# Deeper load and preparation lookahead in the ordered feed-forward step pipeline

A Trainium2 kernel in Tile, reviewed for correctness before it was run.

## The reference

~~~python
import math
import jax, jax.numpy as jnp
from jax import lax
import numpy as np
D_MODEL = 1024
BATCH = 1
SEQ = 1024
DEPTH = 1
DEC_BATCH = 1
DEC_SEQ = 32
PAST_LEN = 128
CHUNK = 64
D_MIX = D_MODEL
CONV_DIM = D_MIX // 2
CONV_WIDTH = 3
N_HEADS = 8
HEAD_DIM = (D_MIX - CONV_DIM) // N_HEADS
N_KV_HEADS = 2
GROUP = N_HEADS // N_KV_HEADS
N_IDX_HEADS = 8
IDX_DIM = 64
TOPK_MAX = 256
N_BUCKETS = 32
REL_MAX_DIST = 128
D_FF = 4 * D_MODEL
Q_BLOCK = 128
ALPHA = (2 * DEPTH) ** 0.25
BETA = (8 * DEPTH) ** -0.25
LN_EPS = 1e-5
NEG = -1e30
SPLIT_SIZES = (CONV_DIM, CONV_DIM, CONV_DIM, N_HEADS * HEAD_DIM, N_KV_HEADS * HEAD_DIM,
               N_KV_HEADS * HEAD_DIM, N_IDX_HEADS * IDX_DIM, IDX_DIM, N_IDX_HEADS)
D_IN_PROJ = sum(SPLIT_SIZES)
kernel_name = "hybrid_conv_dsa_streaming_step"
def _split_points():
    pts, acc = [], 0
    for s in SPLIT_SIZES[:-1]:
        acc += s
        pts.append(acc)
    return pts
def _layernorm(x, g, b):
    xf = x.astype(jnp.float32)
    mu = jnp.mean(xf, axis=-1, keepdims=True)
    xc = xf - mu
    var = jnp.mean(xc * xc, axis=-1, keepdims=True)
    y = xc * lax.rsqrt(var + LN_EPS) * g.astype(jnp.float32) + b.astype(jnp.float32)
    return y.astype(x.dtype)
def _t5_bucket(rel):
    nb = N_BUCKETS // 2
    ret = (rel > 0).astype(jnp.int32) * nb
    n = jnp.abs(rel)
    max_exact = nb // 2
    nf = jnp.maximum(n, 1).astype(jnp.float32)
    large = max_exact + (jnp.log(nf / max_exact) / math.log(REL_MAX_DIST / max_exact)
                         * (nb - max_exact)).astype(jnp.int32)
    large = jnp.minimum(large, nb - 1)
    return ret + jnp.where(n < max_exact, n, large)
def _gather_rows(a, idx):
    return jax.vmap(lambda ab, ib: ab[ib])(a, idx)
def _sparse_attend(q, qi, wi, k, v, ki, q_pos, k_top, rel_bias):
    Bn, T = q.shape[0], q.shape[1]
    L = k.shape[1]
    f32 = jnp.float32
    s = jnp.einsum('btnd,bld->btnl', qi.astype(f32), ki.astype(f32)) * (IDX_DIM ** -0.5)
    score = jnp.einsum('btnl,btn->btl', jax.nn.relu(s), wi.astype(f32))
    limit = jnp.minimum((q_pos // CHUNK + 1) * CHUNK, L)
    admissible = jnp.arange(L, dtype=jnp.int32)[None, :] < limit[:, None]
    score = jnp.where(admissible[None], score, -jnp.inf)
    _, idx = lax.top_k(score, k_top)
    valid = idx < limit[None, :, None]
    k_sel = _gather_rows(k, idx).astype(f32)
    v_sel = _gather_rows(v, idx).astype(f32)
    qg = q.reshape(Bn, T, N_KV_HEADS, GROUP, HEAD_DIM).astype(f32)
    logits = jnp.einsum('btgrd,btkgd->btgrk', qg, k_sel) * (HEAD_DIM ** -0.5)
    bucket = _t5_bucket(idx - q_pos[None, :, None])
    bias = rel_bias.astype(f32)[bucket]
    bias = bias.reshape(Bn, T, k_top, N_KV_HEADS, GROUP).transpose(0, 1, 3, 4, 2)
    logits = jnp.where(valid[:, :, None, None, :], logits + bias, NEG)
    p = jax.nn.softmax(logits, axis=-1)
    out = jnp.einsum('btgrk,btkgd->btgrd', p, v_sel)
    return out.reshape(Bn, T, N_HEADS * HEAD_DIM).astype(q.dtype)
def _attention(q, qi, wi, k, v, ki, q_pos, k_top, rel_bias):
    Bn, T = q.shape[0], q.shape[1]
    if T > Q_BLOCK and T % Q_BLOCK == 0:
        nb = T // Q_BLOCK
        def blk(a):
            return jnp.swapaxes(a.reshape((Bn, nb, Q_BLOCK) + a.shape[2:]), 0, 1)
        xs = (blk(q), blk(qi), blk(wi), q_pos.reshape(nb, Q_BLOCK))
        out = lax.map(lambda t: _sparse_attend(t[0], t[1], t[2], k, v, ki, t[3], k_top, rel_bias), xs)
        return jnp.swapaxes(out, 0, 1).reshape(Bn, T, N_HEADS * HEAD_DIM)
    return _sparse_attend(q, qi, wi, k, v, ki, q_pos, k_top, rel_bias)
def _layer(x, conv_prev, k_past, v_past, ki_past, pos0,
           w_in, conv_w, w_o, ln1_g, ln1_b, w_ff1, w_ff2, ln2_g, ln2_b, rel_bias):
    Bn, T, _ = x.shape
    proj = x @ w_in
    gb, gc, h, q, k, v, qi, ki, wi = jnp.split(proj, _split_points(), axis=-1)
    u = gc * h
    u_pad = jnp.concatenate([conv_prev.astype(u.dtype), u], axis=1)
    y = conv_w[0] * u_pad[:, 0:T]
    for j in range(1, CONV_WIDTH):
        y = y + conv_w[j] * u_pad[:, j:j + T]
    conv_out = gb * y
    new_conv = u_pad[:, -(CONV_WIDTH - 1):]
    q = q.reshape(Bn, T, N_HEADS, HEAD_DIM)
    k = k.reshape(Bn, T, N_KV_HEADS, HEAD_DIM)
    v = v.reshape(Bn, T, N_KV_HEADS, HEAD_DIM)
    qi = qi.reshape(Bn, T, N_IDX_HEADS, IDX_DIM)
    wi = wi * (N_IDX_HEADS ** -0.5)
    k_all = jnp.concatenate([k_past.astype(k.dtype), k], axis=1)
    v_all = jnp.concatenate([v_past.astype(v.dtype), v], axis=1)
    ki_all = jnp.concatenate([ki_past.astype(ki.dtype), ki], axis=1)
    L = k_all.shape[1]
    k_top = min(TOPK_MAX, L // 4)
    q_pos = pos0 + jnp.arange(T, dtype=jnp.int32)
    attn = _attention(q, qi, wi, k_all, v_all, ki_all, q_pos, k_top, rel_bias)
    mix = jnp.concatenate([conv_out, attn], axis=-1) @ w_o
    x = _layernorm(ALPHA * x + mix, ln1_g, ln1_b)
    hid = jax.nn.relu(x @ w_ff1)
    ff = (hid * hid) @ w_ff2
    x = _layernorm(ALPHA * x + ff, ln2_g, ln2_b)
    return x, k, v, ki, new_conv
def setup_inputs(seed: int = 0) -> dict:
    key = jax.random.key(seed)
    ks = jax.random.split(key, 20)
    f32 = jnp.float32
    nrm = lambda k, shape, s: jax.random.normal(k, shape, f32) * s
    return {
        "x_prompt": nrm(ks[0], (BATCH, SEQ, D_MODEL), 1.0),
        "x_sample": nrm(ks[1], (DEC_BATCH, DEC_SEQ, D_MODEL), 1.0),
        "cache_k": nrm(ks[2], (DEPTH, DEC_BATCH, PAST_LEN, N_KV_HEADS, HEAD_DIM), 1.0),
        "cache_v": nrm(ks[3], (DEPTH, DEC_BATCH, PAST_LEN, N_KV_HEADS, HEAD_DIM), 1.0),
        "cache_kidx": nrm(ks[4], (DEPTH, DEC_BATCH, PAST_LEN, IDX_DIM), 1.0),
        "state_conv": nrm(ks[5], (DEPTH, DEC_BATCH, CONV_WIDTH - 1, CONV_DIM), 1.0),
        "w_in": nrm(ks[6], (DEPTH, D_MODEL, D_IN_PROJ), D_MODEL ** -0.5),
        "conv_w": nrm(ks[7], (DEPTH, CONV_WIDTH, CONV_DIM), CONV_WIDTH ** -0.5),
        "w_o": nrm(ks[8], (DEPTH, D_MIX, D_MODEL), BETA * D_MIX ** -0.5),
        "ln1_g": 1.0 + nrm(ks[9], (DEPTH, D_MODEL), 0.02),
        "ln1_b": nrm(ks[10], (DEPTH, D_MODEL), 0.02),
        "w_ff1": nrm(ks[11], (DEPTH, D_MODEL, D_FF), D_MODEL ** -0.5),
        "w_ff2": nrm(ks[12], (DEPTH, D_FF, D_MODEL), BETA * D_FF ** -0.5),
        "ln2_g": 1.0 + nrm(ks[13], (DEPTH, D_MODEL), 0.02),
        "ln2_b": nrm(ks[14], (DEPTH, D_MODEL), 0.02),
        "rel_bias": nrm(ks[15], (N_BUCKETS, N_HEADS), 0.1),
    }
def reference(x_prompt, x_sample, cache_k, cache_v, cache_kidx, state_conv,
              w_in, conv_w, w_o, ln1_g, ln1_b, w_ff1, w_ff2, ln2_g, ln2_b, rel_bias):
    hp, hs = x_prompt, x_sample
    Bp = x_prompt.shape[0]
    pk, pv, pki, pc, sk, sv, ski, sc = [], [], [], [], [], [], [], []
    for l in range(DEPTH):
        lw = (w_in[l], conv_w[l], w_o[l], ln1_g[l], ln1_b[l], w_ff1[l], w_ff2[l], ln2_g[l], ln2_b[l], rel_bias)
        zero_conv = jnp.zeros((Bp, CONV_WIDTH - 1, CONV_DIM), hp.dtype)
        empty_kv = jnp.zeros((Bp, 0, N_KV_HEADS, HEAD_DIM), hp.dtype)
        empty_ki = jnp.zeros((Bp, 0, IDX_DIM), hp.dtype)
        hp, k_n, v_n, ki_n, c_n = _layer(hp, zero_conv, empty_kv, empty_kv, empty_ki, 0, *lw)
        pk.append(k_n); pv.append(v_n); pki.append(ki_n); pc.append(c_n)
        hs, k_n, v_n, ki_n, c_n = _layer(hs, state_conv[l], cache_k[l], cache_v[l], cache_kidx[l], PAST_LEN, *lw)
        sk.append(k_n); sv.append(v_n); ski.append(ki_n); sc.append(c_n)
    return (hp, hs, jnp.stack(pk), jnp.stack(pv), jnp.stack(pki), jnp.stack(pc),
            jnp.stack(sk), jnp.stack(sv), jnp.stack(ski), jnp.stack(sc))
_drawn_inputs = setup_inputs
def setup_inputs(seed=0):
    import zlib
    import numpy as np
    out = dict(_drawn_inputs(seed))
    spreads = {}
    factors = {'ln1_g': 2.73, 'ln1_b': 2.764, 'ln2_g': 2.748, 'ln2_b': 2.873, 'rel_bias': 8.0}
    for name, (base, spread) in spreads.items():
        noise = np.random.default_rng([zlib.crc32(name.encode()), seed]).standard_normal(out[name].shape)
        drawn = base * np.exp(spread * noise) if base else spread * noise
        out[name] = __import__('jax').numpy.asarray(drawn.astype(out[name].dtype))
    for name, factor in factors.items():
        out[name] = (out[name] * factor).astype(out[name].dtype)
    return out
~~~

## The kernel before

This version passed the check below.

Parts that the change does not touch are left out, as marked.

~~~python
import math
from contextlib import ExitStack
import numpy as np
import concourse.bass as bass
import concourse.tile as tile
from concourse import mybir
from concourse._compat import with_exitstack
F32 = mybir.dt.float32
F32R = mybir.dt.float32r
BF16 = mybir.dt.bfloat16
I32 = mybir.dt.int32
AF = mybir.ActivationFunctionType
OP = mybir.AluOpType
PSUM = bass.MemoryType.PSUM
DRAM = bass.MemoryType.DRAM
T, TP, TS, D = 1056, 1024, 32, 1024
KALL = 1184
CHUNKS = [(0, 384), (384, 384), (768, 288)]
H, Q = 528, 264
QUARTERS = [(792, Q), (528, Q), (264, Q), (0, Q)]
CLASSIC = (14, 30, 15, 31)
PAIRS = [(0, 1, 2, 3, 4), (5, 6, 7, 8, 9), (10, 11, 12, 13)]
IDX_CHUNKS = [(256, 384), (640, 416)]
Q_LO = 256
ALPHA = 2.0 ** 0.25
EPS = 1e-5
TB = 3
SB = 6
LB = 6
PB = 3
MMB, QKB, TRB, PVB = 1, 2, 3, 1
WB, RB = 3, 2
WB2, RB2 = 6, 4
XB, XR, AB, PB2 = 4, 4, 2, 5
NEGP = -(2.0 ** 100)
LOWEST = -(2.0 ** 126)
BIG = 2.0 ** 127
KP = 160
PLAN = (
# ... lines 40 to 49 left out
MID = tuple("w00 w01 w02 x20 w03 w04 l10 l11 l12 x10 w05 w06 w07 l00 f00 f10 f01 l01 f11 l02 x00 tt "
# ... lines 51 to 53 left out
E = mybir.EngineType
ORDERED = {E.DVE, E.Activation, E.Pool, E.PE, E.SP}
# ... lines 56 to 58 left out
def hybrid_layer(ctx, tc, xT, win, wkw, wo, w1, w2, ckT, cv, ckiT, scT, cw, lnp, rb, cst, oh,
                 yT, kT_o, vT_o, kiT_o, pc_o, sc_o):
    nc = tc.nc
    V, S, G, PE = nc.vector, nc.scalar, nc.gpsimd, nc.tensor
    consts = ctx.enter_context(tc.tile_pool(name="consts", bufs=1))
    dram = ctx.enter_context(tc.tile_pool(name="dram", bufs=1, space=DRAM))
    big = ctx.enter_context(tc.tile_pool(name="big", bufs=1))
    area = big.tile([128, 8 * T], F32R, name="area")
    small = ctx.enter_context(tc.tile_pool(name="small", bufs=3))
    early = ExitStack()
    wp = early.enter_context(tc.tile_pool(name="wp", side="right", bufs=WB))
    scr = early.enter_context(tc.tile_pool(name="scr", side="right", bufs=1))
    def new_whl():
        return wp.tile([128, 2, 512], F32R, name="whl")
    def new_wraw():
        return wp.tile([128, 512], F32, name="wraw", bufs=RB)
    phase1 = ExitStack()
    ph = phase1.enter_context(tc.tile_pool(name="ph", bufs=1))
    proj_phase = ExitStack()
    pa = proj_phase.enter_context(tc.tile_pool(name="pa", bufs=1))
    psum = proj_phase.enter_context(tc.tile_pool(name="psum", bufs=1, space=PSUM))
    def mm_ps():
        return psum.tile([128, 512], F32, name="mm", bufs=3)
    def qk_ps():
        return psum.tile([128, 512], F32, name="qk", bufs=4)
    def tr_ps():
        return psum.tile([128, 512], F32, name="tr", bufs=1)
# ... lines 86 to 103 left out
    def dense(ps, wh, wl, xh, xl, cols):
        K = len(xh)
# ... lines 106 to 112 left out
    def tmp(shape, name, dt=F32, bufs=TB):
        n = int(np.prod(shape[1:]))
        t = pa.tile([128, 1200], dt, name=name, tag="t", bufs=bufs)
# ... lines 116 to 119 left out
    def stg(shape, name, dt=F32):
        n = int(np.prod(shape[1:]))
        t = pa.tile([128, 384], dt, name=name, tag="g", bufs=SB)
# ... lines 123 to 126 left out
    def slot(shape, name, dt=F32R):
        n = int(np.prod(shape[1:]))
        t = pa.tile([128, T], dt, name=name, tag="s", bufs=8)
# ... lines 130 to 135 left out
    xt = [big.tile([128, 2, T], F32R, name=f"xh{i}", tag=f"big{i}") for i in range(4)]
# ... lines 137 to 149 left out
    cs = consts.tile([128, 384], F32, name="cs")
    nc.sync.dma_start(cs, cst)
    ident, anti, ones = cs[:, 0:128], cs[:, 128:256], cs[:, 256:384]
    lnw = consts.tile([128, 4, 8], F32, name="lnw")
    nc.scalar.dma_start(lnw, lnp)
    cwt = consts.tile([128, 4, 3], F32, name="cwt")
    nc.scalar.dma_start(cwt, cw)
    eps = consts.tile([128, 1], F32, name="eps")
    V.memset(eps, EPS)
    antir = consts.tile([128, 128], F32R, name="antir")
# ... lines 160 to 174 left out
    ckr = small.tile([64, 128], F32, name="ckr", bufs=1)
    nc.scalar.dma_start(ckr, ckiT)
    wi = consts.tile([128, 9, 8], F32, name="wi")
    def evac_kw(ps, c0, n):
# ... lines 179 to 181 left out
        for t in range(max(2, c0 // 128), (c0 + n + 127) // 128):
            R = 128 if t < 8 else 32
# ... lines 184 to 213 left out
    def scores(t):
        R, N, k0 = (128, (t + 1) * 128, KP) if t < 8 else (32, 160, 0)
        s = ph.tile([128, N], F32, name=f"s{t}")
# ... lines 217 to 236 left out
    rbt = small.tile([32, 8], F32, name="rbt", bufs=1)
# ... lines 238 to 242 left out
    far = small.tile([8, 1], F32, name="far", bufs=1)
# ... lines 244 to 246 left out
    vd = dram.tile([8, 384], F32, name="vd")
    nc.sync.dma_start(vd, vb)
    kh = [ph.tile([128, KALL], F32R, name=f"kh{g}") for g in range(2)]
    kl = [ph.tile([128, KALL], F32R, name=f"kl{g}") for g in range(2)]
# ... lines 251 to 267 left out
    vv = ph.tile([128, 10, 256], F32R, name="vv")
# ... lines 269 to 273 left out
    def evac_v(ps, c0, n):
# ... lines 275 to 277 left out
        for o in range(0, n, 128):
            R = min(128, n - o)
# ... lines 280 to 321 left out
    qd = dram.tile([8, 128, T], F32R, name="qd")
# ... lines 323 to 333 left out
    z = [big.tile([128, 2, T], F32, name=f"z{i}", tag=f"big{i}") for i in range(4)]
# ... lines 335 to 344 left out
    def topk(ts, on_act):
        nb = len(ts)
        cand = small.tile([128, nb], I32, name="cand")
        cnt = small.tile([128, nb], F32, name="cnt")
        v = small.tile([128, nb], I32, name="v")
        dims = [(score[t], score[t].shape[0], score[t].shape[1], 256 if t < 8 else 40) for t in ts]
        V.memset(cnt, 0.0)
        def junk(R, N):
            return scr.tile([128, 768], F32, name="junka" if on_act else "junk").bitcast(BF16)[:R, :N]
        def scratch(R, n, name):
            return scr.tile([128, 768], F32, name=name)[:R, :n]
# ... lines 356 to 375 left out
        if on_act:
            up = small.tile([128, 2, nb], F32, name="up", bufs=1)
# ... lines 378 to 387 left out
            x = small.tile([128, nb], I32, name="x", bufs=1)
# ... lines 389 to 391 left out
        for i, (s, R, N, k) in enumerate(dims):
            th = f32(cand[:R, i:i + 1])
            V.tensor_scalar(junk(R, N), s, th, -float(k), op0=OP.is_gt, op1=OP.add, accum_out=cnt[:R, i:i + 1])
            lim = small.tile([128, 1], F32, name="lim", bufs=1)
            V.tensor_scalar(lim[:R], cnt[:R, i:i + 1], -NEGP, None, op0=OP.mult)
            prev = 0.0
            for c, n in key_chunks(N):
# ... lines 399 to 402 left out
                if c + n < N:
                    carry = small.tile([128, 1], F32, name="carry", bufs=1)
# ... lines 405 to 412 left out
    pb = phase1.enter_context(tc.tile_pool(name="pb", reuse_waits="tile", bufs=1))
    psums = ExitStack()
    psum_m = psums.enter_context(tc.tile_pool(name="psum_m", reuse_waits="tile", bufs=MMB, space=PSUM))
    psum_b = phase1.enter_context(tc.tile_pool(name="psum_b", reuse_waits="tile", bufs=1, space=PSUM))
    def mm_ps():
        return psum_m.tile([128, 512], F32, name="mm_b")
    def st_ps():
        return psum_m.tile([128, 512], F32, name="st_b", bufs=1)
    def qk_ps():
        return psum_b.tile([128, 512], F32, name="qk_b", bufs=QKB)
    def tr_ps():
        return psum_b.tile([128, 512], F32, name="tr_b", bufs=TRB)
    qs_, ao_, done = {}, {}, {}
    def load_q(t, g):
        R = 128 if t < 8 else 32
        qs_[t, g] = pb.tile([128, 4, R], F32R, name="q", bufs=3)
        G.dma_start(qs_[t, g], qd[4 * g:4 * g + 4, :, t * 128:t * 128 + R].rearrange("h p t -> p h t"))
    def pv_ps():
        return psum_b.tile([128, 512], F32, name="pv_b", bufs=PVB)
    hh, hl = [], []
    for g in range(2):
        hh.append(pb.tile([128, 4, 256], F32R, name=f"hh{g}"))
        hl.append(pb.tile([128, 4, 256], F32R, name=f"hl{g}"))
        hr = pb.tile([128, 4, 256], F32, name="hr", tag="pt", bufs=PB)
# ... lines 437 to 441 left out
    edge = consts.tile([128, 256], F32, name="edge")
# ... lines 443 to 449 left out
    def att_softmax(t, g2):
# ... lines 451 to 458 left out
        mx = small.tile([128, 2, 2], F32, name="mx")
        ls = []
        for i in range(2):
            L = pb.tile([128, 1024], F32, name="L", tag="L", bufs=LB)[:R, :N]
# ... lines 463 to 477 left out
        nm = small.tile([128, 2], F32, name="nm")
# ... lines 479 to 483 left out
        sm = small.tile([128, 2], F32, name="sm")
        for h in range(2):
            S.activation(ls[h], ls[h], AF.Exp, bias=nm[:R, h:h + 1], accum_out=sm[:R, h:h + 1])
        rs = small.tile([128, 2], F32, name="rs")
# ... lines 488 to 491 left out
    def att_values(t, g2, ls):
        R = 128 if t < 8 else 32
        kts = list(range(t + 1)) if t < 8 else [8, 9]
        g, q0 = g2 // 2, t * 128
        if g2 == 0:
            ao_[t] = pb.tile([128, 4, 128], F32, name="ao")
        ao = ao_[t]
        pv = pv_ps()
        for i0 in range(0, len(kts), 2):
            pair = kts[i0:i0 + 2]
            ps = tr_ps()
            for i, kt in enumerate(pair):
                K = 128 if kt < 9 else 32
# ... lines 505 to 507 left out
            pt = pb.tile([128, 2, 512], F32R, name="pt", tag="pt", bufs=PB)
# ... lines 509 to 515 left out
            for i, kt in enumerate(pair):
                K = 128 if kt < 9 else 32
# ... lines 518 to 540 left out
    def wide(name, n):
        return scr.tile([128, 768], F32, name=name).rearrange("p (a b) -> p a b", a=2)[:, :, :n]
# ... lines 543 to 567 left out
    def ln_scale(c0, n, which, var):
        rstd = scr.tile([128, 384], F32, name="rstd")
# ... lines 570 to 577 left out
    def conv_job(d):
        w = load_w(wo[d][:, 0:512], 4, 128)
        w_o_conv(d, w, conv0_h, conv0_l, slice(0, 384), CHUNKS[0],
                 scr.tile([128, 768], F32, name="tie")[:, :384])
# ... lines 582 to 615 left out
    wp2 = ctx.enter_context(tc.tile_pool(name="wp2", reuse_waits="tile", bufs=1))
    ff1_pools = ExitStack()
    ff = ff1_pools.enter_context(tc.tile_pool(name="ff", reuse_waits="tile", bufs=1))
    psum2 = psums.enter_context(tc.tile_pool(name="psum2", reuse_waits="tile", bufs=6, space=PSUM))
    def new_whl():
        return wp2.tile([128, 2, 512], F32R, name="whl2", bufs=WB2)
    def new_wraw():
        return wp2.tile([128, H], F32, name="wraw2", bufs=RB2)
    def mm_ps():
        return psum2.tile([128, 512], F32, name="mm2")
    xf = {n: ff.tile([128, 2, 4, H], F32R, name=f"b{n}") for n in ("11", "21", "22", "12")}
    zd = dram.tile([8, 128, T], F32, name="zd")
    hd = dram.tile([14, 7, 128, H], F32, name="hd")
    he = dram.tile([4, 128, T], F32, name="he")
# ... lines 630 to 646 left out
    def ff1(e, w, chunk):
# ... lines 648 to 651 left out
        r = ff.tile([128, Q], F32, name="r", bufs=2)
# ... lines 653 to 656 left out
    def combine_x1():
        early.close()
        rp = ff1_pools.enter_context(tc.tile_pool(name="rp", side="right", reuse_waits="tile", bufs=1))
# ... lines 660 to 662 left out
        xf["t3"] = rp.tile([128, 2, 4, H], F32R, name="bt3")
        xf["t4"] = ff.tile([128, 2, 4, H], F32R, name="bt4", tag="b12")
# ... lines 665 to 683 left out
    acc_pool = ctx.enter_context(tc.tile_pool(name="acc", reuse_waits="tile", bufs=4, space=PSUM))
    def new_acc():
        return acc_pool.tile([128, 2, 512], F32, name="acc")[:, :, :Q]
# ... lines 687 to 703 left out
    rings = [big.tile([128, 4, H], F32, name=f"ring{i}", tag=f"big{i}") for i in range(4)]
    aw = right[0]
    def ff1_steps(p):
# ... lines 707 to 709 left out
        def load(name):
            def f():
                j, o = (16 * (name[0] == "2") + p, 512 * (name[1] == "2"))
                A[name] = aw.tile([128, 512], F32, name=f"a{name}", bufs=AB)
# ... lines 714 to 757 left out
        def e4(d):
# ... lines 759 to 762 left out
            nc.sync.dma_start(hd[p, 6], T4)
        steps = [
            step(["11"], lambda: A["11"], "a", "11", e1),
            step(["21", "22"], s2, "b", "t2", e6),
# ... lines 767 to 772 left out
        if p == 0:
            steps.insert(1, steps.pop(4))
        return steps
    FORM = {"11": 0, "21": 1, "22": 2, "t1": 3, "t2": 4, "t3": 5, "t4": 6}
    pools, U, z = [], [], []
    def open_f2():
        ff1_pools.close()
        f2 = ctx.enter_context(tc.tile_pool(name="f2", reuse_waits="tile", bufs=1))
        pools.append(f2)
        z.extend(big.tile([128, 2, T], F32, name=f"zz{i}", tag=f"big{i}") for i in range(4))
# ... lines 783 to 788 left out
    def hidden_raw():
        return pools[0].tile([128, H], F32, name="xraw2", bufs=XR)
    def keep(accs, ci, first):
        for d in range(4):
            if ci == 0 and first:
                U.append(pools[0].tile([128, H], F32, name=f"u{d}"))
# ... lines 795 to 812 left out
    def ff2_chunk(ci, pairs):
        A, n1, n2, accs = {}, {}, {}, {}
        def load_a(name, p):
            def f():
                t = pools[0].tile([128, 512], F32, name=f"w{name}", bufs=PB2)
                nc.sync.dma_start(t, w2[16 * (name[1] == "2") + p, :, 512 * (name[0] == "2"):][:, :512])
                A[name, p] = t
            return f
        def new_n(name):
            return pools[0].tile([128, 512], F32, name=name, bufs=PB2)
        def form_s2(p):
            n1[p], n2[p] = new_n("n1"), new_n("n2")
            V.tensor_tensor(n1[p], A["21", p], A["22", p], op=OP.add)
            V.tensor_tensor(n2[p], n1[p], A["11", p], op=OP.subtract)
            return n2[p]
        def product(loads, form, to, xn, post):
            first = to.islower()
            to = to.lower()
            out = []
            for i, p in enumerate(pairs):
                got = {}
                def load_x(p=p, got=got):
                    got["x"] = hidden_raw()
                    nc.sync.dma_start(got["x"], hd[p, FORM[xn]])
                def prep(p=p, got=got):
                    got["w"] = split_w(form(p))
                    hl = pools[0].tile([128, 2, H], F32R, name="xhl", bufs=XB)
                    split(got["x"], hl[:, 0], hl[:, 1], lo_eng=V)
                    got["x"] = hl
                def mm(i=i, got=got):
                    if first and i == 0:
                        accs[to] = [new_acc() for _ in range(4)]
                    hl, x = got["w"], got["x"]
                    for d in range(4):
                        wh, wl = (hl[:, a, d * 128:d * 128 + 128] for a in range(2))
                        for c in range(2):
                            cols = slice(c * Q, c * Q + Q)
                            three(accs[to][d][:, c], wh, wl, x[:, 0, cols], x[:, 1, cols],
                                  first and i == 0, i == len(pairs) - 1, not first)
                out.append(Step([load_a(n, p) for n in loads] + [load_x], [prep], [mm]))
            out[-1].post.append(lambda: post(accs[to]))
            return out
        P1 = product(["11"], lambda p: A["11", p], "a", "11", lambda a: keep(a, ci, True))
        P2 = product(["12"], lambda p: A["12", p], "A", "21", add_z(0, 0, ci == 0))
        P6 = product(["21", "22"], form_s2, "b", "t2", lambda a: keep(a, ci, False))
        P7 = product([], lambda p: add_w(A["11", p], A["21", p], OP.subtract), "c", "t3", add_z(1, 1, ci == 0))
        P4 = product([], lambda p: A["22", p], "C", "t4", add_z(1, 0, ci == 0))
        P5 = product([], lambda p: n1[p], "d", "t1", add_z(1, 1))
        P3 = product([], lambda p: add_w(A["12", p], n2[p], OP.subtract), "D", "22", add_z(0, 1, ci == 0))
        return P1, P2, P6, P7, P4, P5, P3
    def run(steps, ahead, ahead_load):
        n = len(steps)
        for i in range(-ahead_load, n):
            if i + ahead_load < n:
                for f in steps[i + ahead_load].load:
                    f()
            if 0 <= i + ahead < n:
                for f in steps[i + ahead].prep:
                    f()
            if i >= 0:
                for f in steps[i].mm + steps[i].post:
                    f()
    eh, ew = {}, {}
    def classic_x(e, half):
        got = []
        def load():
            got.append(hidden_raw())
            nc.sync.dma_start(got[0], he[e, :, half * H:half * H + H])
        def prep():
            hi, lo = (area[:, i * H:i * H + H] for i in (4 * e + 2 * half, 4 * e + 2 * half + 1))
            split(got[0], hi, lo, lo_eng=V)
            eh[e, half] = hi, lo
        return load, prep
    tags = ["w11"] * 5 + ["w21"] * 5 + ["w22"] * 5 + ["u0"]
    def classic_w(e, m):
        got = []
        def load():
            got.append(new_wraw()[:, :512])
            nc.sync.dma_start(got[0], w2[CLASSIC[e], :, m * 512:m * 512 + 512])
        def prep():
            ts = []
            for _ in range(2):
                tag = tags.pop(0)
                ts.append(pools[0].tile([128, H if tag == "u0" else 512], F32R, name=f"ew{len(tags)}", tag=tag,
                                        bufs=1 if tag == "u0" else PB2)[:, :512])
            split(got[0], *ts)
            ew[e, m] = ts
        return load, prep
    def classic(d, half, c, ps):
        cols = slice(c * Q, c * Q + Q)
        o = d % 4 * 128
        for e in range(4):
            wh, wl = ew[e, d // 4]
            xhi, xlo = eh[e, half]
            three(ps, wh[:, o:o + 128], wl[:, o:o + 128], xhi[:, cols], xlo[:, cols], e == 0, e == 3)
    def unit(tag):
        return pools[0].tile([128, 2, Q], F32, name=f"ln_{tag}", tag=f"ln_{tag}")
    def small_sum(pairs):
        ps = new_acc()[:, 0]
        for i, (a, b) in enumerate(pairs):
            PE.matmul(ps, a, b, start=(i == 0), stop=(i == len(pairs) - 1))
        return ps
    def y_out(c0, n):
        for j in range(8):
            zj = z[j // 2][:, j % 2, c0:c0 + n]
            S.activation(zj, zj, AF.Identity, bias=lnw[:, 3, j:j + 1])
            nc.sync.dma_start(yT[j * 128:j * 128 + 128, c0:c0 + n], zj)
    def ln2(c0, n, E):
        cols = slice(c0, c0 + n)
        s1 = unit("s1")
        for i in range(1, 4):
            E.tensor_tensor(s1, z[0][:, :, cols] if i == 1 else s1, z[i][:, :, cols], op=OP.add)
        mean = small_sum([(ones, s1[:, a]) for a in range(2)])
        s2 = unit("s2")
        for i in range(4):
            zi = z[i][:, :, cols]
            V.tensor_tensor(zi, zi, mean[:, None].to_broadcast([128, 2, n]), op=OP.subtract)
            if i == 0:
                S.activation(s2, zi, AF.Square)
            else:
                sq = unit("sqa" if i % 2 else "sqb")
                S.activation(sq, zi, AF.Square)
                E.tensor_tensor(s2, s2, sq, op=OP.add)
        var = small_sum([(ones, s2[:, a]) for a in range(2)])
        rstd = unit("rstd")[:, 0]
        S.activation(rstd, var, AF.Sqrt, bias=eps)
        V.reciprocal(rstd, rstd)
        for j in range(8):
            zj = z[j // 2][:, j % 2, cols]
            V.scalar_tensor_tensor(zj, zj, lnw[:, 2, j:j + 1], rstd, op0=OP.mult, op1=OP.mult)
        y_out(c0, n)
    def plain(q):
        for d in range(8):
            ps = new_acc()[:, 0]
            classic(d, q // 2, q % 2, ps)
            zs = z_half(d, q // 2)[:, q % 2 * Q:q % 2 * Q + Q]
            V.tensor_tensor(zs, ps, zs, op=OP.add)
    def last_tokens():
        c0, n = H + Q, Q
        cols = slice(c0, c0 + n)
        ztile = [z[d // 2][:, d % 2, cols] for d in range(8)]
        sums = unit("s1")
        off = unit("s2")[:, 0]
        def centre(d, e):
            e.tensor_tensor(ztile[d], ztile[d], off, op=OP.add)
        def square(d):
            sq = unit("sqa" if d % 2 else "sqb")[:, 0]
            S.activation(sums[:, 1] if d == 0 else sq, ztile[d], AF.Square)
            if 0 < d < 7:
                V.tensor_tensor(sums[:, 0], ztile[0] if d == 1 else sums[:, 0], ztile[d], op=OP.add)
                V.tensor_tensor(sums[:, 1], sums[:, 1], sq, op=OP.add)
            return sq
        for d in range(8):
            ps = new_acc()[:, 0]
            classic(d, 1, 1, ps)
            V.tensor_tensor(ztile[d], ps, ztile[d], op=OP.add)
            if d == 0:
                ln2(H, Q, G)
            if d == 2:
                mid = small_sum([(ones, z[0][:, a, cols]) for a in range(2)])
                S.activation(off, mid, AF.Copy, scale=-4.0)
                for i in range(4, 8):
                    centre(i, G)
            if d == 3:
                for i in range(4):
                    centre(i, V)
                    square(i)
            if d > 3:
                sq = square(d)
        with tc.manual_schedule(engines={mybir.EngineType.DVE}):
            mean = small_sum([(ones, sums[:, 0]), (ones, ztile[7])])
            var = small_sum([(ones, sums[:, 1]), (ones, sq)])
            mean2 = unit("s2")[:, 0]
            S.activation(mean2, mean, AF.Square)
            pair = unit("rstd")
            mean1, rstd = pair[:, 0], pair[:, 1]
            S.activation(mean1, mean, AF.Copy)
            for i in range(4):
                zi = z[i][:, :, cols]
                e, m = (V, mean) if i < 2 else (G, mean1)
                e.tensor_tensor(zi, zi, m[:, None].to_broadcast([128, 2, n]), op=OP.subtract)
                if i == 0:
                    V.tensor_tensor(mean2, var, mean2, op=OP.subtract)
                    S.activation(rstd, mean2, AF.Sqrt, bias=eps)
                if i == 1:
                    V.reciprocal(rstd, rstd)
                if i > 0:
                    for d in range(2 * i - 2, 2 * i if i < 3 else 8):
                        V.scalar_tensor_tensor(ztile[d], ztile[d], lnw[:, 2, d:d + 1], rstd, op0=OP.mult, op1=OP.mult)
        y_out(c0, n)
    steps = [st for p in range(14) for st in ff1_steps(p)]
    n = len(steps)
    for ci, pairs in enumerate(PAIRS):
        P1, P2, P6, P7, P4, P5, P3 = ff2_chunk(ci, pairs)
        steps += P1 + P2 + P6 + P7 + P4
        if ci < len(PAIRS) - 1:
            steps += P5 + P3
    steps[n].load[:0] = [open_f2]
    for i in range(4):
        steps[n + 2 + i].load.append(load_z(i))
    for j in range(8):
        load, prep = classic_x(j % 4, j // 4)
        steps[-25 + j].load.append(load)
        steps[-25 + j].prep.append(prep)
    for j in range(4):
        P7[j].post.insert(0, fold(j))
    with tc.manual_schedule(engines=ORDERED):
        run(steps, 2, 4)
    for j in range(8):
        for f in classic_w(j % 4, j // 4):
            f()
    plain(0)
    ln2(0, Q, V)
    plain(1)
    run(P5, 2, 4)
    ln2(Q, Q, V)
    run(P3, 2, 4)
    plain(2)
    last_tokens()
def _consts():
    cst = np.zeros((128, 384), np.float32)
    cst[:, 0:128] = np.eye(128)
    cst[:, 128:256] = np.eye(128)[::-1]
    cst[:, 256:384] = 1.0 / D
    rel = np.arange(384) - 255
    n = np.abs(rel)
    large = 8 + sum((n >= e).astype(np.int64) for e in (12, 16, 23, 32, 46, 64, 91))
    bucket = np.where(rel > 0, 16, 0) + np.where(n < 8, n, large)
    oh = (np.arange(32)[:, None] == bucket[None, :]).astype(np.float32)
    return cst, oh
def _tiles(w, cols):
    k = w.shape[0] // 128
    return w[:, cols].reshape(k, 128, -1).transpose(1, 0, 2).reshape(128, -1)
def _layout(i):
    w = i["w_in"][0]
    order = [2304 + 128 * j for j in range(4)] + [2048, 2176]
    for j in range(4):
        order += [512 + 128 * j, 1024 + 128 * j, 128 * j]
    order += [1536 + 128 * j for j in range(4)]
    wo = i["w_o"][0]
    rows = list(range(512))
    for j in range(4):
        rows += list(range(512 + 64 * j, 576 + 64 * j)) + list(range(768 + 64 * j, 832 + 64 * j))
    wo = wo[rows]
    w1, w2 = i["w_ff1"][0], i["w_ff2"][0]
    cst, oh = _consts()
    return {
        "xT": np.concatenate([i["x_prompt"][0], i["x_sample"][0]]).T,
        "win": np.stack([_tiles(w, slice(c, c + 128)) for c in order]),
        "wkw": _tiles(w, slice(2816, 2888)),
        "wo": np.stack([_tiles(wo, slice(128 * j, 128 * j + 128)) for j in range(8)]),
        "w1": np.stack([_tiles(w1, slice(128 * j, 128 * j + 128)) for j in range(32)]),
        "w2": w2.reshape(32, 128, 1024),
        "ckT": i["cache_k"][0, 0].reshape(128, 128).T,
        "cv": i["cache_v"][0, 0].reshape(128, 128),
        "ckiT": i["cache_kidx"][0, 0].T,
        "scT": i["state_conv"][0, 0].T.reshape(4, 128, 2).transpose(1, 0, 2),
        "cw": i["conv_w"][0].T.reshape(4, 128, 3).transpose(1, 0, 2),
        "lnp": np.stack([i[n][0].reshape(8, 128).T for n in ("ln1_g", "ln1_b", "ln2_g", "ln2_b")], axis=1),
        "rb": i["rel_bias"],
        "cst": cst,
        "oh": oh,
    }
_OUTS = [(D, T), (128, T), (128, T), (64, T), (128, 4, 2), (128, 4, 2)]
def kernel(**inputs):
    import concourse.bacc as _bacc
    from concourse.bass_utils import run_bass_kernel_spmd as _run
    nc = _bacc.Bacc("TRN2", target_bir_lowering=False, num_devices=1)
    arrays, args = {}, []
    for name, a in _layout({k: np.asarray(v) for k, v in inputs.items()}).items():
        a = np.ascontiguousarray(a)
        arrays[f"in_{name}_dram"] = a
        args.append(nc.dram_tensor(f"in_{name}_dram", a.shape, mybir.dt.from_np(a.dtype), kind="ExternalInput").ap())
    for i, shape in enumerate(_OUTS):
        args.append(nc.dram_tensor(f"out_{i}_dram", shape, F32, kind="ExternalOutput").ap())
    with tile.TileContext(nc, schedule_with_timeline_sim=True) as tc:
        hybrid_layer(tc, *args)
    r = _run(nc, [arrays], core_ids=[0])
    yT, kT, vT, kiT, pc, sc = (np.asarray(r.results[0][f"out_{i}_dram"]) for i in range(len(_OUTS)))
    def rows(a):
        return np.ascontiguousarray(a.T)
    def conv(a):
        return np.ascontiguousarray(a.transpose(2, 1, 0).reshape(1, 1, 2, 512))
    y, k, v, ki = rows(yT), rows(kT), rows(vT), rows(kiT)
    return (y[:TP].reshape(1, TP, D), y[TP:].reshape(1, TS, D),
            k[:TP].reshape(1, 1, TP, 2, 64), v[:TP].reshape(1, 1, TP, 2, 64), ki[:TP].reshape(1, 1, TP, 64), conv(pc),
            k[TP:].reshape(1, 1, TS, 2, 64), v[TP:].reshape(1, 1, TS, 2, 64), ki[TP:].reshape(1, 1, TS, 64), conv(sc))
~~~

## The change

The two feed-forward matrix products run as one list of steps, each with a load, a prepare and a matmul stage, issued in a fixed order on every engine. The change prepares operands three steps before their matmuls instead of two, and issues loads six steps ahead instead of four. More DMA latency and splitting work should then hide behind the tensor engine. Buffer counts stay as they were, since the raw and split rings have four slots each.

~~~diff
--- before.py
+++ after.py
@@ -1016,9 +1016,9 @@
         steps[-25 + j].prep.append(prep)
     for j in range(4):
         P7[j].post.insert(0, fold(j))
     with tc.manual_schedule(engines=ORDERED):
-        run(steps, 2, 4)
+        run(steps, 3, 6)
     for j in range(8):
         for f in classic_w(j % 4, j // 4):
             f()
     plain(0)
~~~

## The check

The check is the build for the chip, then a run in the instruction-level simulator with its race detector on. The run must end, and the outputs must be finite and agree with the reference within bounds. The ways it can end:

A. it passes
B. a data race: two accesses to the same memory (SBUF, PSUM or DRAM) that nothing orders, a PSUM bank conflict among them
C. a semaphore race: a wait that different increments can meet, or an increment or clear that is not ordered with a wait and can change what the wait sees
D. deadlock or hang: instructions wait on each other for ever, whether the build finds the cycle, the simulator stops, or the run times out
E. NaN or inf turns up in an output or on the way
F. wrong values: finite, but they differ from the reference by more than the check allows
G. a read of memory that was never written or still holds another tile's data, or an access out of bounds
H. the build refuses the kernel: no space, an operand or instruction that the hardware rules do not allow, or a check of the builder such as low-precision accumulation
I. the chip stops the program with an error

## The review, before the run

`run` issues, at iteration i, `load(i+6)`, `prep(i+3)`, `mm(i)` and `post(i)`. Formerly it issued `load(i+4)` and `prep(i+2)`. The block runs under `tc.manual_schedule(engines=ORDERED)`, and ORDERED includes SP, so every load and store on `nc.sync` keeps code order.

**Rotating buffers**
- `xraw2`, XR=4: while step s loads, steps s-1, s-2 and s-3 still await prep. Four are live, which fits exactly.
- `xhl`, XB=4: prep(i+3) coexists with i+2, i+1 and i. Four are live, which fits exactly.
- `whl2`, WB2=6: one per step and four live, which fits.
- `a..` tiles, AB=2: pair p+2 loads at iteration 7p+8. Pair p's last prep is at 7p+3 at the latest. Safe.
- `w12`, PB2=5: next chunk's load is at relative iteration 34+j, and the last use is at 27+j. `w11`, `w21`, `w22`, `n1` and `n2` have more room.
- `classic_x` adds a second `hidden_raw()` on eight steps. A load then waits for prep(s-2), one iteration later in the code. That prep needs only earlier loads, so the wait can be met. The old version also waited on a later prep here.
- PSUM `acc`: four two-bank tiles. The order of `mm` and `post` is unchanged, so accumulation groups and bank use are too.

**Numerics and initialisation**
The arithmetic, operands, shapes and order of accumulation do not change. Tile supplies the semaphores, so a plain race or a stale read is unlikely.

**Handover from the first product to the second**
There are 14·7 = 98 steps before `n`. `steps[n].load[:0] = [open_f2]` now runs at iteration 92 instead of 94. The pools close with three steps unprepared instead of two. A hidden prep in step 95 that allocates from a closed pool would be refused. `add_w` probably uses `wp2`, which stays open.

The first `w11` DMA may wait for late matmuls that read the old `xf` tiles. That was already so.

**The place that deserves the least trust: `load_z` against the rings**
`rings` and the `zz` tiles share tags `big0` to `big3`, one slot each. `zz{i}` gets its slot at its first write, which is `load_z(i)`. That write must wait for every access to `ring{i}`, including the DMAs that store hidden forms into `hd`.

`steps[n + 2 + i].load.append(load_z(i))` places these loads at steps 100 to 103:
- With 4 ahead they fall at iterations 96, 97, 98 and 99. Loads 2 and 3 come after `post(97)`, the last epilogue of the first product.
- With 6 ahead they fall at iterations 94, 95, 96 and 97. All four precede `post(97)`, because load comes first within an iteration.

The seventh product of pair 13 must yield at least one stored form in `post(97)`. `nc.sync.dma_start(hd[p, 6], T4)` shows that such stores go through SP. Sixteen half-width ring blocks and seven forms per pair suggest two rings per pair, so odd pair 13 would use rings 2 and 3. That matches the old placement, where exactly loads 2 and 3 came after the last epilogue.

If `load_z` is also on `nc.sync`, as the visible loads of this phase are, SP reaches `load_z(2)` or `load_z(3)` first. It waits there for a ring slot whose last reader is an `hd` store behind it in the same ordered queue. The Trainium skill's "DMA: Bandwidth & Descriptors" page says semaphore waits are held by the issuing sequencer, so nothing can pass. None of the rotating buffer counts above helps, because the wait is for the `big` tags, which have one slot each. The slot scheduler should find this cycle at build time.

Only the hidden lines could break the argument. `load_z` might use a queue with no part in the final epilogue, or the last form might be stored from a tile outside the rings.

Chances: A 17%, B 1%, C 1%, D 74%, E 1%, F 2%, G 1%, H 3%, I 0%.
Forecast: D.

## The result

The version deadlocked.

~~~text
DeadlockException: Deadlock detected!
Tile zz2_10794 (needed by I-10942, InstDMACopy from kernel.py::785) is waiting for a slot of tag 'big2' of pool 'big' (bufs=1); all of that tag's slots are held by ring2_7728.
If the tiles on a line above must be live at the same time, raise bufs= for their tag or give some of them another tag.
  line 1088, in kernel: with tile.TileContext(nc, schedule_with_timeline_sim=True) as tc:
~~~

## Why

**The fault.** Three lines meet here:

- `rings = [big.tile([128, 4, H], F32, name=f"ring{i}", tag=f"big{i}") for i in range(4)]`
- `z.extend(big.tile([128, 2, T], F32, name=f"zz{i}", tag=f"big{i}") for i in range(4))`
- `steps[n + 2 + i].load.append(load_z(i))`

Pool `big` has one slot per tag, so `zz2` can take its place only when every access to `ring2` is done. The third line puts the z loads at fixed steps. Those steps were far enough along while loads ran four steps ahead. The change to `run(steps, 3, 6)` moves every load two iterations earlier and leaves that line as it was.

**The arithmetic.** There are 14 pairs. `FORM` has seven names and `hd` seven blocks per pair, so seven steps per pair is the likely count and `n` is 98. The z load for i=2 sits on step n+4, which is 102.

- With four ahead it is issued in iteration 98, after the mm and post parts of steps 96 and 97, the last two of the first product.
- With six ahead it is issued in iteration 96. Within an iteration `run` does load, then prep, then mm and post, so it now precedes the mm and post parts of both steps.

**The cycle.** In code order the waiter, the first write of `zz2`, now comes first. Work on `ring2` that must finish comes after it. The block runs under `tc.manual_schedule(engines=ORDERED)`, and ORDERED names all five engines, so nothing may pass the waiter on its own queue. The waiter needs `ring2` released, and the release needs work queued behind the waiter. The build reports that `zz2` waits for tag `big2`, held by `ring2`.

The likeliest blocked work is a store of a hidden form. `nc.sync.dma_start(hd[p, 6], T4)` shows such stores on the SP queue.

**What the evidence leaves open.** The message names the waiting copy at line 785, which is not printed, and does not name its engine. It does not say which `ring2` access is stuck. The access could belong to step 96 or to step 97, because the load moved past both. That `zz2` is named, and not `zz0`, fits odd pairs using rings 2 and 3, but no printed line shows that use.

**What has no visible part in it.** Raising prep from two to three moves no load, and the cycle described above needs no prep. The four-deep `xraw2` and `xhl` rings are not named in the message. Both numbers changed in one run, however, so no run separates them. `open_f2` also moved two iterations earlier, to 92, and the message does not mention it.

**Repair, not run.** Change the hook to `steps[n + 4 + i].load.append(load_z(i))`. With six ahead, the z loads return to iterations 96 to 99, where they stood relative to every mm and post in the passing version. The first `add_z` post belongs to the end of `P2`, at step 107, so the data is still requested well before it. This removes the reversed order itself.

`run(steps, 3, 4)` would restore the same iterations but give up the deeper loads; it was not run either. More `bufs` or another tag, as the message suggests, would also break the wait if SBUF had room. The two tiles are meant to follow one another, so the extra space would buy nothing else. Whether a further fault lies behind this one is not known.

## On a chip

The build stops, so no program reaches a chip. If the same order were emitted with its waits, the queue would stand for ever at the z load. The Trainium skill's page "Debugging Trainium Hangs" lists an unsatisfiable set of dependencies or semaphore waits as a cause of hangs; the rest follows from the code's order.

## The review in hindsight

The review named the cause and the letter. The deciding step was to recompute the hard-coded hook under the new lookahead: "With 6 ahead they fall at iterations 94, 95, 96 and 97." It then tied this to the single slot that `ring{i}` and `zz{i}` share and to the ordered queue. It even reasoned that rings 2 and 3 would be the held ones, and the message names `ring2`.

One link was firmer than the code allowed: "The seventh product of pair 13 must yield at least one stored form in `post(97)`." The order and contents of the last steps are in lines left out. For `zz2`, issued in iteration 96, the argument did not need it: a `ring2` access in step 96 could close the cycle as well. The review did say that hidden lines could overturn the conclusion.

## What to carry to other kernels

When a lookahead depth changes, list every hook placed at a fixed step offset and recompute the iteration in which it now runs. Check each hook that first writes a tile sharing a one-slot tag with an earlier tile: under a manual engine order, see whether an access of the earlier tile, or anything that access needs, is queued behind that write. Counting only the ring buffers that the lookahead feeds does not cover such handovers.
